# Modulation products of chunks 20 to 43 taken two chunks at a time, as 128-row by 1024-column pieces, with new counters and a new schedule

A Trainium2 kernel in raw Bass, reviewed for correctness before it was run.

## The reference

~~~python
import jax, jax.numpy as jnp
from jax import lax
import numpy as np
D_MODEL = 2048
BATCH = 1
SEQ = 256
DEPTH = 2
HEAD_DIM = 128
N_HEADS = D_MODEL // HEAD_DIM
N_SB_HEADS = N_HEADS // 2
N_FOX_HEADS = N_HEADS - N_SB_HEADS
Q_BLOCK = 128
POOL_WINDOWS = (2, 4, 8, 16)
N_POOL_GROUPS = len(POOL_WINDOWS)
POOL_GROUP = D_MODEL // N_POOL_GROUPS
D_FF = ((int(8 * D_MODEL / 3) + 255) // 256) * 256
CONV_WIDTH = 3
N_MOD = 6
EPS = 1e-6
N_ATTN_LAYERS = (DEPTH + 1) // 2
N_POOL_LAYERS = DEPTH // 2
kernel_name = "stickbreak_fox_pool_convffn_adaln"
def rms_norm(x, gain):
    xf = x.astype(jnp.float32)
    y = xf * lax.rsqrt(jnp.mean(xf * xf, axis=-1, keepdims=True) + EPS)
    return (y * gain.astype(jnp.float32)).astype(x.dtype)
def modulate(h, shift, scale):
    return h * (1.0 + scale[:, None, :]) + shift[:, None, :]
def attention_mixer(h, w_in, b_forget, w_out):
    B, S, D = h.shape
    proj = h @ w_in
    qkv = proj[..., :3 * D].reshape(B, S, 3, N_HEADS, HEAD_DIM)
    q = qkv[:, :, 0].transpose(0, 2, 1, 3)
    k = qkv[:, :, 1].transpose(0, 2, 1, 3)
    v = qkv[:, :, 2].transpose(0, 2, 1, 3)
    f_logit = proj[..., 3 * D:].astype(jnp.float32) + b_forget.astype(jnp.float32)
    F = jnp.cumsum(jax.nn.log_sigmoid(f_logit), axis=1).transpose(0, 2, 1)
    nb = S // Q_BLOCK
    q_blocks = q.reshape(B, N_HEADS, nb, Q_BLOCK, HEAD_DIM).transpose(2, 0, 1, 3, 4)
    F_blocks = F.reshape(B, N_FOX_HEADS, nb, Q_BLOCK).transpose(2, 0, 1, 3)
    starts = jnp.arange(nb, dtype=jnp.int32) * Q_BLOCK
    s_idx = jnp.arange(S)
    v_sb, v_fx = v[:, :N_SB_HEADS], v[:, N_SB_HEADS:]
    scale = HEAD_DIM ** -0.5
    def block(args):
        qb, Fq, start = args
        t_idx = start + jnp.arange(Q_BLOCK)
        z = jnp.einsum('bhqd,bhkd->bhqk', qb, k).astype(jnp.float32) * scale
        z_sb, z_fx = z[:, :N_SB_HEADS], z[:, N_SB_HEADS:]
        strict = s_idx[None, :] < t_idx[:, None]
        log_rest = jnp.where(strict, jax.nn.log_sigmoid(-z_sb), 0.0)
        log_after = lax.cumsum(log_rest, axis=3, reverse=True) - log_rest
        w_sb = jnp.where(strict, jnp.exp(jax.nn.log_sigmoid(z_sb) + log_after), 0.0)
        o_sb = jnp.einsum('bhqk,bhkd->bhqd', w_sb.astype(v.dtype), v_sb)
        causal = s_idx[None, :] <= t_idx[:, None]
        logits = z_fx + Fq[..., :, None] - F[:, :, None, :]
        p = jax.nn.softmax(jnp.where(causal, logits, -jnp.inf), axis=-1)
        o_fx = jnp.einsum('bhqk,bhkd->bhqd', p.astype(v.dtype), v_fx)
        return jnp.concatenate([o_sb, o_fx], axis=1)
    out = lax.map(block, (q_blocks, F_blocks, starts))
    out = out.transpose(1, 0, 3, 2, 4).reshape(B, S, D)
    return out @ w_out
def pool_mixer(h, w_pool, pool_scale):
    B, S, D = h.shape
    hf = h.astype(jnp.float32).reshape(B, S, N_POOL_GROUPS, POOL_GROUP)
    cs = jnp.cumsum(hf, axis=1)
    pos = jnp.arange(S)
    diffs = []
    for g, w in enumerate(POOL_WINDOWS):
        c_g = cs[:, :, g]
        lagged = jnp.pad(c_g, ((0, 0), (w, 0), (0, 0)))[:, :S]
        count = jnp.minimum(pos + 1, w).astype(jnp.float32)[None, :, None]
        diffs.append((c_g - lagged) / count - hf[:, :, g])
    d = jnp.stack(diffs, axis=2).astype(h.dtype)
    y = jnp.einsum('bsgc,gce->bsge', d, w_pool).reshape(B, S, D)
    return y * pool_scale
def conv_ffn(h, w_up, conv_w, conv_b, w_down):
    S = h.shape[1]
    u = h @ w_up
    up = jnp.pad(u, ((0, 0), (CONV_WIDTH - 1, 0), (0, 0)))
    y = conv_b
    for i in range(CONV_WIDTH):
        y = y + up[:, i:i + S] * conv_w[i]
    a, g = jnp.split(y, 2, axis=-1)
    return (jax.nn.silu(g) * a) @ w_down
def setup_inputs(seed: int = 0) -> dict:
    key = jax.random.key(seed)
    ks = jax.random.split(key, 16)
    n = jax.random.normal
    D, F2 = D_MODEL, 2 * D_FF
    return {
        "x": n(ks[0], (BATCH, SEQ, D), jnp.float32),
        "c": n(ks[1], (BATCH, D), jnp.float32),
        "w_mod": n(ks[2], (DEPTH, D, N_MOD * D), jnp.float32) * (0.5 * D ** -0.5),
        "b_mod": n(ks[3], (DEPTH, N_MOD * D), jnp.float32) * 0.02,
        "norm_gain": 1.0 + 0.1 * n(ks[4], (DEPTH, 2, D), jnp.float32),
        "w_attn_in": n(ks[5], (N_ATTN_LAYERS, D, 3 * D + N_FOX_HEADS), jnp.float32) * D ** -0.5,
        "b_forget": jax.random.uniform(ks[6], (N_ATTN_LAYERS, N_FOX_HEADS), jnp.float32, 1.0, 4.0),
        "w_attn_out": n(ks[7], (N_ATTN_LAYERS, D, D), jnp.float32) * D ** -0.5,
        "w_pool": n(ks[8], (N_POOL_LAYERS, N_POOL_GROUPS, POOL_GROUP, POOL_GROUP), jnp.float32) * POOL_GROUP ** -0.5,
        "pool_scale": 1.0 + 0.1 * n(ks[9], (N_POOL_LAYERS, D), jnp.float32),
        "w_up": n(ks[10], (DEPTH, D, F2), jnp.float32) * D ** -0.5,
        "conv_w": n(ks[11], (DEPTH, CONV_WIDTH, F2), jnp.float32) * CONV_WIDTH ** -0.5,
        "conv_b": n(ks[12], (DEPTH, F2), jnp.float32) * 0.02,
        "w_down": n(ks[13], (DEPTH, D_FF, D), jnp.float32) * D_FF ** -0.5,
        "final_gain": 1.0 + 0.1 * n(ks[14], (D,), jnp.float32),
    }
def reference(x, c, w_mod, b_mod, norm_gain, w_attn_in, b_forget, w_attn_out, w_pool, pool_scale,
              w_up, conv_w, conv_b, w_down, final_gain):
    cond = jax.nn.silu(c)
    for l in range(DEPTH):
        mod = cond @ w_mod[l] + b_mod[l]
        sh1, sc1, g1, sh2, sc2, g2 = jnp.split(mod, N_MOD, axis=-1)
        h = modulate(rms_norm(x, norm_gain[l, 0]), sh1, sc1)
        i = l // 2
        if l % 2 == 0:
            y = attention_mixer(h, w_attn_in[i], b_forget[i], w_attn_out[i])
        else:
            y = pool_mixer(h, w_pool[i], pool_scale[i])
        x = x + g1[:, None, :] * y
        h = modulate(rms_norm(x, norm_gain[l, 1]), sh2, sc2)
        x = x + g2[:, None, :] * conv_ffn(h, w_up[l], conv_w[l], conv_b[l], w_down[l])
    return rms_norm(x, final_gain)
_drawn_inputs = setup_inputs
def setup_inputs(seed=0):
    import zlib
    import numpy as np
    out = dict(_drawn_inputs(seed))
    spreads = {}
    factors = {'conv_b': 7.199}
    for name, (base, spread) in spreads.items():
        noise = np.random.default_rng([zlib.crc32(name.encode()), seed]).standard_normal(out[name].shape)
        drawn = base * np.exp(spread * noise) if base else spread * noise
        out[name] = __import__('jax').numpy.asarray(drawn.astype(out[name].dtype))
    for name, factor in factors.items():
        out[name] = (out[name] * factor).astype(out[name].dtype)
    return out
~~~

## The kernel before

This version passed the check below.

Parts that the change does not touch are left out, as marked.

~~~python
from contextlib import ExitStack
import concourse.bass as bass
from concourse import mybir
ALU = mybir.AluOpType
ACT = mybir.ActivationFunctionType
F32 = mybir.dt.float32
F32R = mybir.dt.float32r
AX_X = mybir.AxisListType.X
P = 128
NEG = -1.0e30
EPS = 1e-6
ds = bass.ds
def decoder_trunk(nc, x, c, w_mod, b_mod, norm_gain, w_attn_in, b_forget, w_attn_out, w_pool,
                  pool_scale, w_up, conv_w, conv_b, w_down, final_gain, out):
    _, SEQ, D = x.shape
    LAYERS = w_mod.shape[0]
    F2 = w_up.shape[2]
    FF = F2 // 2
    NF = b_forget.shape[1]
    HD = 128
    QT = SEQ // P
    KT = D // P
    FT = FF // P
    FT2 = 2 * FT
    assert SEQ == 256 and D == 2048 and LAYERS == 2 and NF == 8 and FT == 44
    SCALE = float(HD) ** -0.5
    NH = D // HD
    NSB = NH - NF
    UNIT_K, UNIT_N = 4, 512
    Q_QKV, Q_OUT, Q_UP, Q_DOWN = 12, 4, 2 * FT // 4, FT // 4
    QUAD_OUT = Q_QKV
    QUAD_FFN = [Q_QKV + Q_OUT, Q_QKV + Q_OUT + Q_UP + Q_DOWN + 1]
    QUAD_POOL = QUAD_FFN[1] - 1
    QUADS = QUAD_FFN[1] + Q_UP + Q_DOWN
    UNITS = 4 * QUADS
    START = 24
    H0 = START
    BLOCKS = [(0, 4), (4, 4), (8, 3)]
    G_OUT = Q_QKV
    G_FFN = [G_OUT + 4, G_OUT + 4 + 2 * 11 + 12 + 4]
    G_POOL = G_FFN[1] - 4
    CHUNKS = w_mod.shape[2] // 512
    SH1, SC1, G1, SH2, SC2, G2 = [16 * n for n in range(6)]
    with ExitStack() as ctx:
        def sb(name, shape, dt=F32):
            return ctx.enter_context(nc.sbuf_tensor(name, shape, dt))
        def sem(name):
            return ctx.enter_context(nc.semaphore(name))
# ... lines 49 to 89 left out
        ps = ctx.enter_context(nc.psum_tensor("ps", [P, 8, 512], F32))
# ... lines 91 to 100 left out
        K_OF, Q_OF, V_OF = (kT, k1, kT, k3), (qT, q1, qT, qT), (vv, v1, vv, vv)
# ... lines 102 to 114 left out
        GAIN, PSC, FGAIN = 16, 80, 96
# ... lines 116 to 123 left out
        def extra(c_all, j):
            return isinstance(c_all, int) and 2 <= c_all < 8 and j >= 5
        def mod_landing(c_all, j):
            if isinstance(c_all, int) and c_all < 2:
                return (early_landed[4 * c_all + j - 4], 16) if j >= 4 else (mod_landed[j], 16 * c_all + 16)
# ... lines 129 to 135 left out
            return mod_landed[j % 4], 32 * c_all + 16 * (j // 4) - 16
        def gate_bank(c_all):
            return 4 if c_all >= 44 else (4, 5, 6, 4)[c_all % 4]
        def bank_tile(g2, t):
# ... lines 140 to 144 left out
        ROWS = [112, 96, 96] + [FT2] * 8
        XD = [0, 0, 24, 32, 56]
        T_BANKS = {1: ((2, 3), (4, 5), (6, 7), (2, 3)), 2: ((4, 5), (6, 7), (4, 5), (6, 7)),
                   3: ((4, 5), (6, 7), (4, 5), (6, 7))}
        GATE_BANKS = {0: (4, 5, 6, 4), 1: (4, 5, 6, 7), 2: (4, 5, 6, 7)}
# ... lines 150 to 160 left out
        prm_ready = sem("prm_ready")
        x_t = sem("x_transposed")
        x_copied = sem("x_copied")
        cond_s = sem("cond_silu")
        hi_ready = sem("hi_ready")
        lo_ready = sem("lo_ready")
        sub_used = sem("sub_used")
        bank0_free = sem("bank0_free")
        bank1_free = sem("bank1_free")
        mod_first = sem("mod_first")
        mod_acc = sem("mod_acc")
        mod_added = sem("mod_added")
        mod_red = sem("mod_reduced")
        mod_ready = sem("mod_ready")
        col_ready = sem("col_ready")
        sq_ready = sem("sq_ready")
        rn_ready = sem("rn_ready")
        xn0_ready = sem("xn0_ready")
        xn_dve = sem("xn_dve")
        xn_act = sem("xn_act")
        x_done = sem("x_done")
        gps_ready = sem("gps_ready")
        gate_fill = sem("gate_fill")
        gate_bias = sem("gate_bias_landed")
        gate_ready = sem("gate_ready")
# ... lines 186 to 221 left out
        SCHED = {}
# ... lines 223 to 233 left out
        ORDER = {"z": 0, "c": 1, "o": 2}
        for v in SCHED.values():
            v.sort(key=lambda s: (ORDER[s[0]], s[1]))
        ALLOC = {}
# ... lines 238 to 271 left out
        OUT_UNITS = [(0, 0), (0, 1), (0, 2), (1, 0), (1, 1), (1, 2), (0, 3), (1, 3)] + \
# ... lines 273 to 276 left out
        CH_MLP = 20
        COST = {"z": (1.0, 0.65), "c": (0.55, 1.08), "o": (0.35, 0.65)}
        COST_F = {"z": (1.9, 1.55), "c": (0.45, 0.33), "o": (0.35, 0.65)}
        FREE = {}
# ... lines 281 to 286 left out
        MOD_AT = {pos: [] for pos in range(POS0, 64)}
# ... lines 288 to 298 left out
        MOD_SUM = {}
# ... lines 300 to 304 left out
        assert sorted(MOD_SUM[p] for p in MOD_SUM) == [MOD_SUM[p] for p in sorted(MOD_SUM)]
        mod_sum_at = MOD_SUM.get
        SUM_INSIDE = (31, 38)
        def o_before(pos):
            return sum(1 for q in SCHED if q < pos for s in SCHED[q] if s[0] == "o")
        MODS = {pos: 8 + sum(1 for p in range(pos) if mod_sum_at(p) is not None) for pos in range(64)}
        STEPS = []
        for g0, n in BLOCKS:
            STEPS += [5.76 - 2.45, 5.76 - 2.45, 5.76 - 2.45, 5.76 - 2.45 - 3.1,
                      5.76 - 2.45, 5.76 - 2.45, 5.76 - 2.45, 5.76 - 2.45 - 6.1] * n
            STEPS += ([5.44 - 2.45] * (n - 1) + [5.44 - 2.45 - 2.4]) * 4
        STEPS[0:3] = [0.0] * 3
        WORK = ([0.0] + [1.33] * 6 + [2.2]) * (44 - CH_MLP)
        MLP_AT, MLP_SUM = {}, {}
        share, spent, room = sum(WORK) / sum(STEPS[:124]), 0.0, 0.01
        for u, free in enumerate(STEPS):
            room += share * free
            MLP_AT[u] = []
            while u > 2 and len(WORK) > 0 and spent + WORK[0] <= room:
                spent += WORK.pop(0)
                n = 8 * (44 - CH_MLP) - len(WORK) - 1
                MLP_AT[u].append((CH_MLP + n // 8, n % 8))
                if n % 8 == 7:
                    MLP_SUM[max([u + 2] + [v + 1 for v in MLP_SUM])] = CH_MLP + n // 8
        assert len(WORK) == 0 and max(MLP_SUM) < len(STEPS)
        def mlp_step(quad, j):
            return 4 * (quad - QUAD_FFN[0]) + j
        DOWN = [(0, 0), (0, 1), (0, 2), (1, 0), (1, 1), (1, 2), (0, 3), (1, 3)] +             [(cg, ks) for cg in (2, 3) for ks in range(4)]
        DOWN_RES = {6: 0, 7: 1, 11: 2, 15: 3}
        LAST_DOWN = [(0, 0), (0, 1), (1, 0), (1, 1), (0, 2), (1, 2),
                     (2, 0), (2, 1), (2, 2), (3, 0), (3, 1), (3, 2)]
        LAST_RES = {4: 0, 5: 1, 8: 2, 11: 3}
        C_IDENT, C_ONES = 2, 3
        C_MASKS = C_ONES + 6 + 2 + 6
        C_POOL = C_MASKS + sum(1 + (2 << gr) - 1 + 4 + 2 for gr in range(4))
        block = ctx.enter_context(nc.Block())
        @block.sync
        def _(sp):
# ... lines 343 to 355 left out
            def load(q, j, src):
                if isinstance(q, int) and q == 0:
                    sp.wait_ge(mod_acc, (22, 24, 26, 34)[j])
                    if j >= 2:
                        sp.wait_ge(x_t, 8)
                elif isinstance(q, int) and 4 * q + j < START + 4:
                    u = 4 * q + j - 4
                    if u == 2:
                        sp.wait_ge(mod_acc, 50)
                    if u % 6 >= 3:
                        sp.wait_ge(lo_ready, split_at(u // 4, u % 4)[0] + 2)
# ... lines 367 to 427 left out
        def _(pool):
# ... lines 429 to 432 left out
            def select(t, cmp, fill, base, cm, step):
                pool.wait_ge(consts, steps[0])
                const(pool.affine_select(out=t, in_=t, compare_op=cmp, fill=fill, base=base,
                                         pattern=[[step, t.shape[-1]]], channel_multiplier=cm))
            def land(l, c_l, j, slot, landed):
                pool.dma_start(slot, w_mod[l, 256 * j:256 * j + 256, ds(512 * c_l, 512)]
                               .rearrange("(k p) n -> p k n", p=P)).then_inc(landed, 16)
            def early_piece(c_all, c_l, j):
                if isinstance(c_all, int) and c_all == 2 or j in (0, 4):
                    if j < 5:
                        piece(0, c_all, c_l, j)
                        return
                    pool.wait_ge(prm_t, 3)
                else:
                    pool.wait_ge(mod_acc, 14 * c_all + 2 * j - 14)
                land(0, c_l, j, mod_slot(2, j), extra_landed[j - 5] if j >= 5 else mod_landed[j])
            def piece(l, c_all, c_l, j):
                if j < 4:
                    if not (isinstance(c_all, int) and c_all == 0):
                        pool.wait_ge(mod_acc, 14 * c_all + 2 * j - 6)
                elif j == 4:
                    pool.wait_ge(mod_first, 2 * c_all + 2)
                else:
                    pool.wait_ge(mod_acc, 14 * c_all + 2 * j - 8)
                land(l, c_l, j, mraw[:, j % 4], mod_landed[j % 4])
            def pieces(l, c0, c1):
                with pool.Fori(c0, c1) as i:
                    for j in range(8):
                        piece(l, i + l * CHUNKS, i, j)
            def first_piece(c_all, j):
                if c_all and j == 0:
                    pool.wait_ge(mod_first, 2 * c_all)
                elif c_all and j < 4:
                    pool.wait_ge(mod_acc, 14 * c_all + 2 * j - 14)
                land(0, first_chunk(c_all), j, mod_slot(c_all, j),
                     early_landed[4 * c_all + j - 4] if j >= 4 and c_all < 2 else mod_landed[j])
            for j in range(2):
                first_piece(0, j)
            const(pool.memset(ident[:, :], 0.0))
            select(ident[:, :], ALU.not_equal, 1.0, 0, 1, -1)
            assert steps[0] == C_IDENT
            for j in range(2, 8):
# ... lines 475 to 499 left out
            def pool_matrix(gr, part):
                w = 2 << gr
                if part == 0:
                    const(pool.memset(pmat[:, gr, :], 1.0 / w))
                    for t in range(w - 1):
                        pool.wait_ge(consts, steps[0])
                        const(pool.memset(pmat[:, gr, t:t + 1], 1.0 / (t + 1)))
                elif part < 3:
# ... lines 508 to 510 left out
                else:
                    for c0 in (0, 256):
                        pool.wait_ge(consts, steps[0])
                        const(pool.tensor_tensor(pmat[:, gr, c0:c0 + P], pmat[:, gr, c0:c0 + P], ident[:, :],
                                                 ALU.subtract))
            pieces(0, 8, 9)
            for gr in range(4):
                for j in range(8):
                    piece(0, 9 + gr, 9 + gr, j)
                    if j % 2:
                        pool_matrix(gr, j // 2)
            assert steps[0] == C_POOL
            pieces(0, 13, CHUNKS)
            pieces(1, 0, CHUNKS)
        @block.tensor
        def _(pe):
            mm = nc.tensor.matmul
            def sub(q, j, h, k, last_half, first, act_hi, act_lo, g2):
                low, s0 = split_at(q, j)
                pe.wait_ge(lo_ready, low + h + 1)
                s = (s0 + h) % 4
                for kk in range(2):
                    for t in range(4):
                        o = bank_tile(g2, t)
                        wh, wl = (w[:, s, kk, t * P:(t + 1) * P] for w in (w_hi, w_lo))
                        ah, al = act_hi[:, k + kk, :], act_lo[:, k + kk, :]
# ... lines 537 to 602 left out
                pe.wait_ge(bank0_free, g - 1)
                pe.wait_ge(bank1_free, g - 1)
            def mod_sum(c_all, a, o_written):
                pe.wait_ge(mod_added, c_all + 1)
                if not (isinstance(c_all, int) and c_all == 0):
                    pe.wait_ge(mod_ready, c_all)
                if o_written:
                    pe.wait_ge(o_lo, o_written)
                for t in range(4):
                    i = mm(ps[:, 7, 256 + t:257 + t], macc[:, a, 0, t * P:(t + 1) * P], ones[:, 0:1],
                           start=True, stop=True)
                i.then_inc(mod_red, 1)
            def mod_flip(c_all, a):
                pe.wait_ge(mod_added, c_all + 1)
                pe.wait_ge(mod_ready, c_all)
                for t in range(4):
                    i = nc.tensor.transpose(ps[:, 7, t * P:(t + 1) * P], macc[:, a, 0, t * P:(t + 1) * P], ident[:, :])
                i.then_inc(mod_red, 1)
            def gate_sum(c_all, a):
                pe.wait_ge(mod_added, c_all + 1)
                pe.wait_ge(mod_ready, c_all)
                mm(ps[:, gate_bank(c_all), :], ones[:, :], macc[:, a, 0, :],
                   start=True, stop=True).then_inc(mod_red, 1)
            def gate_rows(nth, col):
                for cg, bank in enumerate(GATE_BANKS[nth]):
                    if bank in GATE_BANKS[nth][:cg]:
                        pe.wait_ge(gate_ready, 4 * nth + 1)
                    for t in range(4):
                        i = mm(ps[:, bank, t * P:(t + 1) * P], col(4 * cg + t).to_broadcast([P, P]), ident[:, :],
                               start=True, stop=True)
                    i.then_inc(gate_fill, 1)
            def transposes(n, c):
# ... lines 635 to 644 left out
                elif n == 1 and c == 2:
                    pe.wait_ge(mod_ready, CH_MLP)
                for p in range(2):
                    for t in range(2):
# ... lines 649 to 654 left out
            pe.wait_ge(s_c, 16)
            nc.tensor.transpose(ps[:, 7, 0:KT], prow[0:KT, 0:P], ident[0:KT, 0:KT]).then_inc(c_t, 1)
            pe.wait_ge(xn0_ready, 2)
            for b in range(8):
# ... lines 659 to 676 left out
            def scores(n):
                pe.wait_ge(bank1_free, max(3 * (n // 4) + 2, 6))
                if ALLOC[("z", n)] >= 3:
                    pe.wait_ge(att_free, ALLOC[("z", n)] - 2)
# ... lines 681 to 711 left out
            def head_out(n, mods_written):
# ... lines 713 to 721 left out
                pe.wait_ge(mod_ready, mods_written)
                pe.wait_ge(bank1_free, max(3 * (n // 4) + 3, 6))
                w = weights_buf(n)
                va, vb = (V_OF[n // 4][:, a, (n % 4) * HD:(n % 4 + 1) * HD] for a in range(QT))
# ... lines 726 to 796 left out
            for n, (cg, ks) in enumerate(OUT_UNITS):
                pos = 48 + n
                if n == 6:
                    pe.wait_ge(mod_ready, 12)
                    pe.wait_ge(att_free, len(ALLOC))
                    pe.wait_ge(o_lo, NH)
                    gate_rows(0, lambda k: mods[:, G1 + k:G1 + k + 1])
                attention_steps(pos)
                if ks == 0:
                    group_slot_free(G_OUT + cg)
                pe.wait_ge(o_lo, 4 * (ks + 1))
                unit_tok(QUAD_OUT + n // 4, n % 4, 4 * ks, ks == 0, ks == 3, g_hi, g_lo, cg % 2)
            group_slot_free(G_OUT + 5)
            transposes(1, 0)
            transposes(1, 1)
            def mlp_first():
                q, g, nm = QUAD_FFN[0], G_FFN[0], 1
                def chunk_sum(quad, j):
                    c = MLP_SUM.get(mlp_step(quad, j))
                    if c is not None and c < 24:
                        gate_sum(c, (c + 1) % 2)
                    elif c is not None:
                        mod_flip(c, (c + 1) % 2)
                for g0, n in BLOCKS:
                    for i in range(n):
                        first = i == g0 == 0
                        for half in range(2):
                            group_slot_free(g + 2 * i + half)
                            if first and half:
                                pe.wait_ge(t_ready, KT * nm + KT)
                            for ks in range(4):
                                chunk_sum(q + 2 * i + half, ks)
                                unit(q + 2 * i + half, ks, 4 * ks, ks == 0, ks == 3, h_hi, h_lo, half,
                                     h_need=KT * nm)
                                if first and half == 0 and ks < 2:
# ... lines 832 to 852 left out
            def mlp_second():
                q, g = QUAD_FFN[1], G_FFN[1]
                for block, (g0, n) in enumerate(BLOCKS):
                    for i in range(n):
                        first = i == g0 == 0
                        for half in range(2):
# ... lines 859 to 861 left out
                            if block == 0 and i and half:
                                pe.wait_ge(mod_ready, 44 + i)
                            if block == 1 and i == half == 0:
                                pe.wait_ge(mod_ready, 48)
                            for ks in range(4):
                                if block == 0 and i and half == 0 and ks == 2:
# ... lines 868 to 895 left out
            pe.wait_ge(t_ready, 2 * KT)
            pe.wait_ge(mod_ready, 44)
            gate_rows(1, lambda k: gps[:, k:k + 1])
            group_slot_free(G_POOL + 1)
# ... lines 900 to 932 left out
        def _(act):
            def A(o, i, f, **kw):
                return nc.scalar.activation(o, i, f, **kw)
            def split(q, j):
                act.wait_ge(raw_landed[j % 4], 16 * (q + j // 4 + 1))
                for h in range(2):
                    if slots_used(q, j, h) is not None:
                        act.wait_ge(sub_used, slots_used(q, j, h))
                    A(w_hi[:, (split_at(q, j)[1] + h) % 4, :, :],
                      raw[:, j % 4, h * 1024:(h + 1) * 1024].rearrange("p (k n) -> p k n", k=2),
                      ACT.Copy).then_inc(hi_ready, 1)
            def first_products(c_all, a, red):
                act.wait_ge(*mod_landing(c_all, 0))
                if red is not None:
                    act.wait_ge(mod_red, red)
                for kk in range(2):
                    A(macc[:, a, kk, :], mraw[:, 0, kk, :], ACT.Copy,
                      scale=cond[:, kk:kk + 1]).then_inc(mod_first, 1)
            def squares(n, cg):
                for a in range(QT):
                    if n == 0:
                        act.wait_ge(s_x, 16)
                    else:
                        act.wait_ge(x_done, XD[n] + 2 * cg + a + 1)
                        act.wait_ge(sq_ready, 8 * n + 2 * cg + a - 1)
                    A(raw[:, 2 + a, 512 * cg:512 * cg + 512] if n == 0 else junk[:, a, :],
                      x_tok[:, a, 512 * cg:512 * cg + 512], ACT.Square,
                      accum_out=ssq[:, n, a, cg:cg + 1]).then_inc(sq_ready, 1)
            def root(n):
                act.wait_ge(ms_ready, n + 1)
                A(nrm[:, n, 2, :], nrm[:, n, 1, :], ACT.Sqrt).then_inc(rt_ready, 1)
            def sqrt_table():
                A(scrap[:, :], ones[:, 0:1], ACT.Sqrt)
            def gate_copy(nth, cg):
                row = grow_out if nth == 0 else grow_mlp
                act.wait_ge(gate_fill, 4 * nth + cg + 1)
                A(row[:, 512 * cg:512 * cg + 512], ps[:, GATE_BANKS[nth][cg], :], ACT.Copy).then_inc(gate_ready, 1)
            def normalized(n, c):
                if c >= 2:
                    act.wait_ge(x_t, 8 * n + 2 * c - 2)
                A(xn[:, c % 2, 1, :], x_tok[:, 1, 512 * c:512 * c + 512], ACT.Copy,
                  scale=nrm[:, n, 3, 1:2]).then_inc(xn_act, 1)
            def modulate(n, tiles=range(KT)):
                for t in tiles:
                    act.wait_ge(t_ready, n * KT + t + 1)
                    A(h_hi[:, t, :], tmpn[:, t % 4, :] if n else xnT[:, t, :], ACT.Copy).then_inc(hhi_ready, 1)
            act.wait_ge(c_t, 1)
            A(cond[:, :], ps[:, 7, 0:KT], ACT.Silu).then_inc(cond_s, 1)
            act.wait_ge(cond_s, 1)
            first_products(0, 1, None)
# ... lines 983 to 986 left out
            for a in range(QT):
                act.wait_ge(sq_ready, 8)
                A(xn_first[:, a, :], x_tok[:, a, :], ACT.Copy, scale=nrm[:, 0, 3, a:a + 1]).then_inc(xn0_ready, 1)
            first_products(1, 0, None)
            for b in range(8):
                act.wait_ge(x_t, b + 1)
                A(xnT[:, 2 * b:2 * b + 2, :].rearrange("p a n -> p (a n)"), ps[:, b % 4, :],
                  ACT.Copy).then_inc(x_copied, 1)
            for b, (n0, n1) in enumerate(((0, 4), (4, 8), (8, 11))):
                act.wait_ge(prm_t, b + 1)
# ... lines 997 to 1000 left out
            def part_copy(pos):
# ... lines 1002 to 1004 left out
                for b in range(2):
                    A(dst[:, at + 512 * b:at + 512 * b + 512], ps[:, 2 * "kqv".index(kind) + b, :], ACT.Copy,
                      scale=SCALE if kind == "q" else 1.0).then_inc(part_out, 1)
            def start_split(pos):
                split(pos // 4, pos % 4)
# ... lines 1010 to 1023 left out
            def softplus_tail(n):
# ... lines 1025 to 1029 left out
                act.wait_ge(sb_act, 2 * n + 1)
                A(L, L, ACT.Exp, scale=-1.0).then_inc(sb_act, 1)
                act.wait_ge(sb_act, 2 * n + 2)
                A(L, L, ACT.Ln, bias=1.0).then_inc(l_ready, 1)
# ... lines 1034 to 1049 left out
            def head_hi(n):
                act.wait_ge(o_done, n + 1)
                A(g_hi[:, n, :], out_bank(n), ACT.Copy).then_inc(o_hi, 1)
            def attention_steps(pos):
                if pos == 22:
                    act.wait_ge(f_dve, 1)
                    A(fg[:, 1], fg[:, 0], ACT.Abs).then_inc(f_act, 1)
                    act.wait_ge(f_act, 1)
                    A(fg[:, 2], fg[:, 1], ACT.Exp, scale=-1.0).then_inc(f_act, 1)
                    act.wait_ge(f_act, 2)
                    A(fg[:, 3], fg[:, 2], ACT.Ln, bias=1.0).then_inc(f_act, 1)
# ... lines 1061 to 1071 left out
            for pos in range(POS0, 64):
# ... lines 1073 to 1085 left out
                if g is not None:
# ... lines 1087 to 1093 left out
                    for b, bank_free in enumerate((bank0_free, bank1_free)):
                        A(dst[:, 512 * b:512 * b + 512], ps[:, 2 * (g % 2) + b, :], ACT.Copy,
                          scale=SCALE if kind == "q" else 1.0).then_inc(bank_free, 1)
                n = pos - 48
                if n in (6, 7, 11):
# ... lines 1099 to 1126 left out
            def pool_evict(u):
# ... lines 1128 to 1132 left out
                else:
                    act.wait_ge(x_t, 2 * 8 + 2 * u + 6)
                A(zs[:, u % 2, 0, :], ps[:, 2 * (u % 2), :], ACT.Copy).then_inc(bank0_free, 1)
            def conv_last_tap(l, used, dst, first_tile, slot, need):
                act.wait_ge(sub_used, used)
                act.wait_ge(gg_ready, need)
                for t in range(4):
                    A(dst[:, t, :], bank_tile(slot, t), ACT.Identity,
                      scale=prm[:, ds(first_tile + CWcol(l, 2) + t, 1)],
                      bias=prm[:, ds(first_tile + CBcol(l) + t, 1)]).then_inc(conv_act, 1)
            def mlp_first():
                q, g = QUAD_FFN[0], G_FFN[0]
                def chunk_first(quad, j):
                    for c, p in MLP_AT[mlp_step(quad, j)]:
                        if p == 0:
                            first_products(c, (c + 1) % 2, c - 1)
                def chunk_columns(quad, j):
                    c = MLP_SUM.get(mlp_step(quad, j))
                    if c is not None and c >= 24:
                        act.wait_ge(mod_red, c + 1)
                        for t in range(4):
                            i = A(ps[:, 7, t * P:(t + 1) * P], ps[:, 7, t * P:(t + 1) * P], ACT.Copy,
                                  accum_out=colsum[:, c % 2, t:t + 1])
                        i.then_inc(col_ready, 1)
                for g0, n in BLOCKS:
                    for i in range(n):
                        for half in range(2):
                            for ks in range(4):
# ... lines 1161 to 1174 left out
                        for b in range(2):
                            act.wait_ge(gg_ready, 2 * (g0 + i) + b + 2)
                            A(g_hi[:, 4 * i + 2 * b:4 * i + 2 * b + 2, :], yg[:, 2 * b:2 * b + 2, :],
                              ACT.Copy).then_inc(ghi_ready, 1)
                    q += 2 * n
                    g += 2 * n
# ... lines 1181 to 1197 left out
            def low_copy(used, bank, groups):
# ... lines 1199 to 1201 left out
                for b in range(2):
                    A(low[:, 2 * b:2 * b + 2, :], ps[:, bank + 2 * b:bank + 2 * b + 2, SEQ:2 * SEQ],
                      ACT.Copy).then_inc(low_out, 1)
            def last_tap(dst, first_tile, g, need):
                act.wait_ge(gg_ready, need)
# ... lines 1207 to 1215 left out
            def gated_hi(p, i):
                for b in range(2):
                    act.wait_ge(gg_ready, 2 * (11 + p) + b + 2)
                    A(g_hi[:, 4 * i + 2 * b:4 * i + 2 * b + 2, :], yg[:, 2 * b:2 * b + 2, :],
                      ACT.Copy).then_inc(ghi_ready, 1)
            def mlp_second():
                q, g = QUAD_FFN[1], G_FFN[1]
# ... lines 1223 to 1276 left out
        def _(dve):
            V = nc.vector
# ... lines 1279 to 1287 left out
                    if slots_used(q, j, h) is not None:
                        dve.wait_ge(sub_used, slots_used(q, j, h))
                    s = (s0 + h) % 4
                    V.tensor_tensor(w_lo[:, s, :, :],
                                    raw[:, j % 4, h * 1024:(h + 1) * 1024].rearrange("p (k n) -> p k n", k=2),
                                    w_hi[:, s, :, :].bitcast(F32), ALU.subtract).then_inc(lo_ready, 1)
            def piece(c_all, j, a):
                if j:
                    dve.wait_ge(*mod_landing(c_all, j))
                    for kk in range(2):
                        k = 2 * j + kk
                        if j == 1:
                            dve.wait_ge(mod_first, 2 * c_all + kk + 1)
                        else:
                            dve.wait_ge(mod_acc, 14 * c_all + k - 3)
                        V.scalar_tensor_tensor(macc[:, a, kk, :], mod_slot(c_all, j)[:, kk, :], cond[:, k:k + 1],
                                               macc[:, a, kk, :], ALU.mult, ALU.add).then_inc(mod_acc, 1)
                if j == 7:
                    dve.wait_ge(mod_acc, 14 * c_all + 14)
                    V.tensor_tensor(macc[:, a, 0, :], macc[:, a, 0, :], macc[:, a, 1, :],
                                    ALU.add).then_inc(mod_added, 1)
            def mod_bias(c_all, l, c_l):
                dve.wait_ge(mod_red, c_all + 1)
                V.tensor_tensor(mods[:, ds(4 * c_l + 96 * l, 4)], ps[:, 7, 256:260],
                                prm[:, ds(P * (1 + l) + 4 * c_l, 4)], ALU.add).then_inc(mod_ready, 1)
            def gate_row(c_all):
                cg = c_all % 4
                dve.wait_ge(mod_red, c_all + 1)
                dve.wait_ge(gate_bias, 16 if c_all < 24 else 32)
                V.tensor_tensor(grow_mlp[:, 512 * cg:512 * cg + 512], ps[:, gate_bank(c_all), :],
                                grow_mlp[:, 512 * cg:512 * cg + 512], ALU.add).then_inc(mod_ready, 1)
            def norm_stats(n):
                dve.wait_ge(sq_ready, 8 * n + 8)
                step(V.reduce_sum(nrm[:, n, 0, :], ssq[:, n, :, :], AX_X))
                V.tensor_scalar(nrm[:, n, 1, :], nrm[:, n, 0, :], 1.0 / D, EPS, ALU.mult, ALU.add).then_inc(ms_ready, 1)
            def norm_rstd(n):
                dve.wait_ge(rt_ready, n + 1)
                V.reciprocal(nrm[:, n, 3, :], nrm[:, n, 2, :]).then_inc(rn_ready, 1)
                dve.wait_ge(rn_ready, n + 1)
            def norm_gain_vec(n, k0=0, k1=KT):
                l, m = n // 2, n % 2
                dve.wait_ge(mod_ready, k1 // 2 if n == 0 else 24 * l + (20 if m else 8))
                sc = 96 * l + (SC2 if m else SC1)
                step(V.tensor_scalar(amul[:, n, k0:k1], mods[:, sc + k0:sc + k1], 1.0, None, ALU.add))
                step(V.tensor_tensor(amul[:, n, k0:k1], amul[:, n, k0:k1],
                                     prm[:, GAIN + KT * n + k0:GAIN + KT * n + k1], ALU.mult))
            def normalized(n, c):
                if c >= 2:
                    dve.wait_ge(x_t, 8 * n + 2 * c - 2)
                V.tensor_scalar(xn[:, c % 2, 0, :], x_tok[:, 0, 512 * c:512 * c + 512], nrm[:, n, 3, 0:1], None,
                                ALU.mult).then_inc(xn_dve, 1)
            def shift_at(n):
                return 96 * (n // 2) + (SH2 if n % 2 else SH1)
            def scaled(n, t):
# ... lines 1342 to 1351 left out
                V.tensor_scalar(dst, src, amul[:, n, t:t + 1], mods[:, shift_at(n) + t:shift_at(n) + t + 1],
                                ALU.mult, ALU.add).then_inc(t_ready, 1)
            def h_rest(n, t):
                dve.wait_ge(t_ready, n * KT + t + 1)
# ... lines 1356 to 1364 left out
            def residual(g, used, slot, row, col, gates, before):
# ... lines 1366 to 1369 left out
                for a in range(QT):
                    V.tensor_tensor(gated[:, a, :], ps[:, 2 * slot + a, :], row[:, ds(col, 512)],
                                    ALU.mult).then_inc((bank0_free, bank1_free)[a], 1)
                for a in range(QT):
                    dve.wait_ge((bank0_free, bank1_free)[a], g + 1)
                    V.tensor_tensor(x_tok[:, a, ds(col, 512)], x_tok[:, a, ds(col, 512)], gated[:, a, :],
                                    ALU.add).then_inc(x_done, 1)
            def part_add(pos):
                hg, kind, ks = qkv_unit(pos)
# ... lines 1379 to 1384 left out
                for b in range(2):
                    done = part_out if pos < 18 else (bank0_free, bank1_free)[b]
                    V.scalar_tensor_tensor(dst[:, 512 * b:512 * b + 512], ps[:, 2 * slot + b, :],
                                           SCALE if kind == "q" else 1.0, kept[:, 512 * b:512 * b + 512],
                                           ALU.mult, ALU.add).then_inc(done, 1)
            def start_split(pos):
                split(pos // 4, pos % 4)
# ... lines 1392 to 1453 left out
            def take_flipped(n):
                dve.wait_ge(cum_done, n + 1)
                dve.wait_ge(o_done, max(n - 3, NSB))
                V.tensor_copy(weights_buf(n), att_bank(("c", n))).then_inc(att_free, 1)
            def head_lo(n):
# ... lines 1459 to 1461 left out
            def attention_steps(pos):
# ... lines 1463 to 1469 left out
                if pos == 23:
                    dve.wait_ge(f_act, 3)
                    V.scalar_tensor_tensor(nls[:, :, :], fg[:, 0], 0.0, fg[:, 3],
                                           ALU.max, ALU.add).then_inc(f_dve, 1)
                if pos == 25:
                    dve.wait_ge(f_done, 2)
# ... lines 1476 to 1531 left out
            def gate_product(p):
                for b in range(2):
                    dve.wait_ge(silu_done, 2 * p + b + 1)
                    V.tensor_tensor(yg[:, 2 * b:2 * b + 2, :], yg[:, 2 * b:2 * b + 2, :],
                                    ya[:, 2 * b:2 * b + 2, :], ALU.mult).then_inc(gg_ready, 1)
            def gated_lo(p, i):
                for b in range(2):
                    dve.wait_ge(ghi_ready, 2 * p + b + 1)
                    V.tensor_tensor(g_lo[:, 4 * i + 2 * b:4 * i + 2 * b + 2, :], yg[:, 2 * b:2 * b + 2, :],
                                    g_hi[:, 4 * i + 2 * b:4 * i + 2 * b + 2, :].bitcast(F32),
                                    ALU.subtract).then_inc(glo_ready, 1)
            def mlp_first():
                q, g = QUAD_FFN[0], G_FFN[0]
                gates, before = 4, 8
                def chunk_pieces(quad, j):
                    for c, p in MLP_AT[mlp_step(quad, j)]:
                        piece(c, p, (c + 1) % 2)
                def chunk_bias(quad, j):
                    c = MLP_SUM.get(mlp_step(quad, j) - 1)
                    if c is not None and c < 24:
                        gate_row(c)
                    elif c is not None:
                        dve.wait_ge(col_ready, c - 23)
                        at = P * (1 + c // CHUNKS) + 4 * (c % CHUNKS)
                        V.tensor_tensor(mods[:, 96 + 4 * (c - 24):96 + 4 * (c - 24) + 4], colsum[:, c % 2, :],
                                        prm[:, at:at + 4], ALU.add).then_inc(mod_ready, 1)
                for g0, n in BLOCKS:
                    for i in range(n):
                        for half in range(2):
# ... lines 1561 to 1576 left out
                    if g0 == 0:
                        dve.wait_ge(mod_ready, 24)
                    if n == 4:
                        for i in range(2):
# ... lines 1581 to 1590 left out
                    else:
                        for u in range(12):
                            chunk_pieces(q, u)
                            if u == 8:
                                dve.wait_ge(mod_ready, 24 + 12)
                                V.tensor_tensor(gps[:, :], mods[:, 96 + G1:96 + G1 + KT], prm[:, PSC:PSC + KT],
                                                ALU.mult).then_inc(gps_ready, 1)
                                norm_gain_vec(2)
                            if u < 11:
# ... lines 1600 to 1604 left out
            def low_add(groups, bank):
                for b in range(2):
                    dve.wait_ge(low_out, 2 * groups + b + 1)
                    V.tensor_tensor(low[:, 2 * b:2 * b + 2, :], ps[:, bank + 2 * b:bank + 2 * b + 2, 0:SEQ],
                                    low[:, 2 * b:2 * b + 2, :], ALU.add).then_inc((bank0_free, bank1_free)[b], 1)
            def earlier_taps(dst, first_tile, c0, g):
                for b in range(2):
# ... lines 1612 to 1732 left out
_INS = ["x", "c", "w_mod", "b_mod", "norm_gain", "w_attn_in", "b_forget", "w_attn_out", "w_pool",
        "pool_scale", "w_up", "conv_w", "conv_b", "w_down", "final_gain"]
def kernel(**inputs):
# ... lines 1736 to 1741 left out
    for name in _INS:
        a = np.ascontiguousarray(inputs[name])
        arrays[f"in_{name}"] = a
        args.append(nc.dram_tensor(f"in_{name}", a.shape, mb.dt.from_np(a.dtype), kind="ExternalInput").ap())
    shape = tuple(inputs["x"].shape)
    args.append(nc.dram_tensor("out_0", shape, mb.dt.from_np(np.dtype("float32")), kind="ExternalOutput").ap())
# ... lines 1748 to 1751 left out
~~~

## The change

The modulation chunks computed under the first MLP (20 to 43) are grouped into twelve pairs. Each weight piece becomes 128 rows by 1024 columns, so one ScalarE copy and fifteen VectorE multiply-adds fill both halves of a `macc` buffer. The closing add of the two partial rows disappears and there are a quarter as many start instructions. Two new semaphores, `pair_first` and `pair_acc`, count the pair work, and chunks 44 to 47 keep the old form with their counters rebased by `since`.

~~~diff
--- before.py
+++ after.py
@@ -169,8 +169,10 @@
         bank1_free = sem("bank1_free")
         mod_first = sem("mod_first")
         mod_acc = sem("mod_acc")
         mod_added = sem("mod_added")
+        pair_first = sem("pair_first")
+        pair_acc = sem("pair_acc")
         mod_red = sem("mod_reduced")
         mod_ready = sem("mod_ready")
         col_ready = sem("col_ready")
         sq_ready = sem("sq_ready")
@@ -313,21 +315,33 @@
             STEPS += [5.76 - 2.45, 5.76 - 2.45, 5.76 - 2.45, 5.76 - 2.45 - 3.1,
                       5.76 - 2.45, 5.76 - 2.45, 5.76 - 2.45, 5.76 - 2.45 - 6.1] * n
             STEPS += ([5.44 - 2.45] * (n - 1) + [5.44 - 2.45 - 2.4]) * 4
         STEPS[0:3] = [0.0] * 3
-        WORK = ([0.0] + [1.33] * 6 + [2.2]) * (44 - CH_MLP)
+        WORK = ([0.0] + [1.33] * 15) * ((44 - CH_MLP) // 2)
         MLP_AT, MLP_SUM = {}, {}
         share, spent, room = sum(WORK) / sum(STEPS[:124]), 0.0, 0.01
         for u, free in enumerate(STEPS):
             room += share * free
             MLP_AT[u] = []
             while u > 2 and len(WORK) > 0 and spent + WORK[0] <= room:
                 spent += WORK.pop(0)
                 n = 8 * (44 - CH_MLP) - len(WORK) - 1
-                MLP_AT[u].append((CH_MLP + n // 8, n % 8))
-                if n % 8 == 7:
-                    MLP_SUM[max([u + 2] + [v + 1 for v in MLP_SUM])] = CH_MLP + n // 8
+                MLP_AT[u].append((n // 16, n % 16))
+                if n % 16 == 15:
+                    for odd in range(2):
+                        MLP_SUM[max([u + 2] + [v + 2 for v in MLP_SUM])] = CH_MLP + n // 16 * 2 + odd
         assert len(WORK) == 0 and max(MLP_SUM) < len(STEPS)
+        PAIRS = (44 - CH_MLP) // 2
+        def pair_rows(c):
+            return macc[:, ((c - CH_MLP) // 2 + 1) % 2, (c - CH_MLP) % 2, :]
+        def pair_whole(i):
+            return macc[:, (i + 1) % 2].rearrange("p k n -> p (k n)")
+        def pair_slot(p):
+            return mraw[:, p % 4].rearrange("p k n -> p (k n)")
+        def pair_landing(i, p):
+            return mod_landing(CH_MLP + 2 * i + p // 8, p % 8)
+        def since(c_all):
+            return c_all - 2 * PAIRS if isinstance(c_all, int) and c_all >= 44 else c_all
         def mlp_step(quad, j):
             return 4 * (quad - QUAD_FFN[0]) + j
         DOWN = [(0, 0), (0, 1), (0, 2), (1, 0), (1, 1), (1, 2), (0, 3), (1, 3)] +             [(cg, ks) for cg in (2, 3) for ks in range(4)]
         DOWN_RES = {6: 0, 7: 1, 11: 2, 15: 3}
@@ -458,8 +472,32 @@
             def pieces(l, c0, c1):
                 with pool.Fori(c0, c1) as i:
                     for j in range(8):
                         piece(l, i + l * CHUNKS, i, j)
+            def pair_piece(l, i, c_l, p):
+                if p >= 4:
+                    if p == 4:
+                        pool.wait_ge(pair_first, i + 1)
+                    else:
+                        pool.wait_ge(pair_acc, 15 * i + (p - 4))
+                elif isinstance(i, int) and i == 0:
+                    pool.wait_ge(mod_acc, 14 * CH_MLP + 2 * p - 6)
+                else:
+                    pool.wait_ge(pair_acc, 15 * i + (p - 3))
+                pool.dma_start(pair_slot(p), w_mod[l, P * p:P * p + P, ds(512 * c_l, 1024)]
+                               ).then_inc(mod_landed[p % 4], 16)
+            def late_piece(c_l, j):
+                n = c_l + CHUNKS - 2 * PAIRS
+                if j >= 4:
+                    if j == 4:
+                        pool.wait_ge(mod_first, 2 * n + 2)
+                    else:
+                        pool.wait_ge(mod_acc, 14 * n + 2 * j - 8)
+                elif n == CH_MLP:
+                    pool.wait_ge(pair_acc, 15 * PAIRS + j - 3)
+                else:
+                    pool.wait_ge(mod_acc, 14 * n + 2 * j - 6)
+                land(1, c_l, j, mraw[:, j % 4], mod_landed[j % 4])
             def first_piece(c_all, j):
                 if c_all and j == 0:
                     pool.wait_ge(mod_first, 2 * c_all)
                 elif c_all and j < 4:
@@ -519,10 +557,18 @@
                     piece(0, 9 + gr, 9 + gr, j)
                     if j % 2:
                         pool_matrix(gr, j // 2)
             assert steps[0] == C_POOL
-            pieces(0, 13, CHUNKS)
-            pieces(1, 0, CHUNKS)
+            pieces(0, 13, CH_MLP)
+            for i in range(2):
+                for p in range(16):
+                    pair_piece(0, i, CH_MLP + 2 * i, p)
+            with pool.Fori(2, PAIRS) as i:
+                for p in range(16):
+                    pair_piece(1, i, 2 * i - 4, p)
+            for c_l in range(20, CHUNKS):
+                for j in range(8):
+                    late_piece(c_l, j)
         @block.tensor
         def _(pe):
             mm = nc.tensor.matmul
             def sub(q, j, h, k, last_half, first, act_hi, act_lo, g2):
@@ -611,16 +657,22 @@
                 for t in range(4):
                     i = mm(ps[:, 7, 256 + t:257 + t], macc[:, a, 0, t * P:(t + 1) * P], ones[:, 0:1],
                            start=True, stop=True)
                 i.then_inc(mod_red, 1)
-            def mod_flip(c_all, a):
-                pe.wait_ge(mod_added, c_all + 1)
+            def mod_flip(c_all):
+                pe.wait_ge(pair_acc, 15 * ((c_all - CH_MLP) // 2 + 1))
                 pe.wait_ge(mod_ready, c_all)
                 for t in range(4):
-                    i = nc.tensor.transpose(ps[:, 7, t * P:(t + 1) * P], macc[:, a, 0, t * P:(t + 1) * P], ident[:, :])
+                    i = nc.tensor.transpose(ps[:, 7, t * P:(t + 1) * P], pair_rows(c_all)[:, t * P:(t + 1) * P],
+                                            ident[:, :])
                 i.then_inc(mod_red, 1)
+            def pair_gate_sum(c_all):
+                pe.wait_ge(pair_acc, 15 * ((c_all - CH_MLP) // 2 + 1))
+                pe.wait_ge(mod_ready, c_all)
+                mm(ps[:, gate_bank(c_all), :], ones[:, :], pair_rows(c_all),
+                   start=True, stop=True).then_inc(mod_red, 1)
             def gate_sum(c_all, a):
-                pe.wait_ge(mod_added, c_all + 1)
+                pe.wait_ge(mod_added, since(c_all) + 1)
                 pe.wait_ge(mod_ready, c_all)
                 mm(ps[:, gate_bank(c_all), :], ones[:, :], macc[:, a, 0, :],
                    start=True, stop=True).then_inc(mod_red, 1)
             def gate_rows(nth, col):
@@ -813,11 +865,11 @@
                 q, g, nm = QUAD_FFN[0], G_FFN[0], 1
                 def chunk_sum(quad, j):
                     c = MLP_SUM.get(mlp_step(quad, j))
                     if c is not None and c < 24:
-                        gate_sum(c, (c + 1) % 2)
+                        pair_gate_sum(c)
                     elif c is not None:
-                        mod_flip(c, (c + 1) % 2)
+                        mod_flip(c)
                 for g0, n in BLOCKS:
                     for i in range(n):
                         first = i == g0 == 0
                         for half in range(2):
@@ -947,8 +999,12 @@
                     act.wait_ge(mod_red, red)
                 for kk in range(2):
                     A(macc[:, a, kk, :], mraw[:, 0, kk, :], ACT.Copy,
                       scale=cond[:, kk:kk + 1]).then_inc(mod_first, 1)
+            def pair_start(i):
+                act.wait_ge(*pair_landing(i, 0))
+                act.wait_ge(mod_red, max(CH_MLP + 2 * i - 2, CH_MLP - 1))
+                A(pair_whole(i), pair_slot(0), ACT.Copy, scale=cond[:, 0:1]).then_inc(pair_first, 1)
             def squares(n, cg):
                 for a in range(QT):
                     if n == 0:
                         act.wait_ge(s_x, 16)
@@ -1142,11 +1198,11 @@
                       bias=prm[:, ds(first_tile + CBcol(l) + t, 1)]).then_inc(conv_act, 1)
             def mlp_first():
                 q, g = QUAD_FFN[0], G_FFN[0]
                 def chunk_first(quad, j):
-                    for c, p in MLP_AT[mlp_step(quad, j)]:
+                    for i, p in MLP_AT[mlp_step(quad, j)]:
                         if p == 0:
-                            first_products(c, (c + 1) % 2, c - 1)
+                            pair_start(i)
                 def chunk_columns(quad, j):
                     c = MLP_SUM.get(mlp_step(quad, j))
                     if c is not None and c >= 24:
                         act.wait_ge(mod_red, c + 1)
@@ -1296,17 +1352,26 @@
                     dve.wait_ge(*mod_landing(c_all, j))
                     for kk in range(2):
                         k = 2 * j + kk
                         if j == 1:
-                            dve.wait_ge(mod_first, 2 * c_all + kk + 1)
+                            dve.wait_ge(mod_first, 2 * since(c_all) + kk + 1)
                         else:
-                            dve.wait_ge(mod_acc, 14 * c_all + k - 3)
+                            dve.wait_ge(mod_acc, 14 * since(c_all) + k - 3)
                         V.scalar_tensor_tensor(macc[:, a, kk, :], mod_slot(c_all, j)[:, kk, :], cond[:, k:k + 1],
                                                macc[:, a, kk, :], ALU.mult, ALU.add).then_inc(mod_acc, 1)
                 if j == 7:
-                    dve.wait_ge(mod_acc, 14 * c_all + 14)
+                    dve.wait_ge(mod_acc, 14 * since(c_all) + 14)
                     V.tensor_tensor(macc[:, a, 0, :], macc[:, a, 0, :], macc[:, a, 1, :],
                                     ALU.add).then_inc(mod_added, 1)
+            def pair_step(i, p):
+                if p:
+                    dve.wait_ge(*pair_landing(i, p))
+                    if p == 1:
+                        dve.wait_ge(pair_first, i + 1)
+                    else:
+                        dve.wait_ge(pair_acc, 15 * i + p - 1)
+                    V.scalar_tensor_tensor(pair_whole(i), pair_slot(p), cond[:, p:p + 1], pair_whole(i),
+                                           ALU.mult, ALU.add).then_inc(pair_acc, 1)
             def mod_bias(c_all, l, c_l):
                 dve.wait_ge(mod_red, c_all + 1)
                 V.tensor_tensor(mods[:, ds(4 * c_l + 96 * l, 4)], ps[:, 7, 256:260],
                                 prm[:, ds(P * (1 + l) + 4 * c_l, 4)], ALU.add).then_inc(mod_ready, 1)
@@ -1543,10 +1608,10 @@
             def mlp_first():
                 q, g = QUAD_FFN[0], G_FFN[0]
                 gates, before = 4, 8
                 def chunk_pieces(quad, j):
-                    for c, p in MLP_AT[mlp_step(quad, j)]:
-                        piece(c, p, (c + 1) % 2)
+                    for i, p in MLP_AT[mlp_step(quad, j)]:
+                        pair_step(i, p)
                 def chunk_bias(quad, j):
                     c = MLP_SUM.get(mlp_step(quad, j) - 1)
                     if c is not None and c < 24:
                         gate_row(c)
~~~

## The check

The check is the build for the chip, then a run in the instruction-level simulator with its race detector on. The run must end, and the outputs must be finite and agree with the reference within bounds. The ways it can end:

A. it passes
B. a data race: two accesses to the same memory (SBUF, PSUM or DRAM) that nothing orders, a PSUM bank conflict among them
C. a semaphore race: a wait that different increments can meet, or an increment or clear that is not ordered with a wait and can change what the wait sees
D. deadlock or hang: instructions wait on each other for ever, whether the build finds the cycle, the simulator stops, or the run times out
E. NaN or inf turns up in an output or on the way
F. wrong values: finite, but they differ from the reference by more than the check allows
G. a read of memory that was never written or still holds another tile's data, or an access out of bounds
H. the build refuses the kernel: no space, an operand or instruction that the hardware rules do not allow, or a check of the builder such as low-precision accumulation
I. the chip stops the program with an error

## The review, before the run

**Layout.** The old piece put row `256j + 128kk + p` against `cond[:, 2j+kk]`. The new piece loads rows `P*p` onward and uses `cond[:, p:p+1]`, which is the same pairing. A pair's 1024 columns fill `macc[:, a]` flattened, so `pair_rows(c)` with `(c - CH_MLP) % 2` picks the right 512 columns. The layer-1 column is `2*i - 4`: pair 2 starts at chunk 0 and pair 11 ends at chunk 19. The late loop covers 20 to 23. Every slice stays within 12288 columns.

**`mraw` slots.** Piece p of pair i leaves `pair_acc` at 15i+p.
- For p>4 the refill waits for 15i+p-4, which is the previous user of that slot. For p=4 it waits for `pair_first`.
- For p<4 it waits for 15i+p-3, which is the previous pair's piece 12+p.
- Pair 0 waits for `mod_acc` 274+2p, which is chunk 19's piece p+4.
- Chunk 44 waits for `pair_acc` 177+j, which is pair 11's piece 12+j.

No slot is refilled early, and each `mod_landed` semaphore has one DMA in flight.

**Landing counts.** A pair adds 4×16 to each `mod_landed`, as two old chunks did. `pair_landing` maps p to chunk p//8 and piece p%8, so thresholds agree, and chunk 44 resumes at the old numbers.

**`macc` reuse.** Pair i uses buffer (i+1)%2.
- Pair 0 waits for `mod_red` 19, so chunk 18 has been read. Pair 1 waits for 20, so chunk 19 has been read.
- Pair i≥2 waits for 18+2i, which is the second chunk of pair i-2.
- Chunk 44 on buffer 1 needs pair 10 read (42), and the old c-1 rule gives 43. Chunk 45 on buffer 0 needs 44 and gets 44.

**Counters after the gap.** Chunks 0 to 19 leave `mod_first` 40, `mod_acc` 280 and `mod_added` 20. Chunk 44 with `since` = 20 waits for 41 and 42, then 280+k-3, then 294, then `mod_added` 21. `late_piece` uses n=20 likewise. `mod_red` and `mod_ready` still advance once per chunk.

**Schedule.** `WORK` has 192 entries costing 239.4, and `sum(STEPS[:124])` is about 266.2, so the share is about 0.90.
- Pair 0 ends at step 13, with sums at steps 15 and 17. Pair 1 ends at step 22, with sums at 24 and 26.
- Chunk 23's bias runs at VectorE step 27, before `dve.wait_ge(mod_ready, 24)` that follows step 31.
- The last piece falls at step 123, with sums at 125 and 127 and the last bias at 128. This satisfies `max(MLP_SUM) < len(STEPS)`, which is 132.
- The wait for 36 at u == 8 needs only chunk 35, which is far earlier.

**Deadlock.** ScalarE's `pair_start(i)` needs piece 12 of pair i-1. At most about 2.98 of work is released per step and pieces 13 to 15 cost 3.99, so piece 12 falls in an earlier step. The `mod_red` it needs comes from a PE sum four steps after pair i-2 ended, and pairs are at least seven steps apart. A last piece, the next start and the next first accumulate can share a step, but the old schedule did that at step 13 too.

**PSUM.** The gate sums use banks 4, 5, 6, 4. Chunk 23's return to bank 4 waits for `mod_ready` 23, after chunk 20 was consumed. Flips in bank 7 wait for `mod_ready` c, after ScalarE's in-place pass and the bias add. `gate_rows(1, …)` still waits for 44.

**Operands and numerics.** `pair_start` writes all 1024 columns before any read, so nothing uninitialised is read. A single fp32 chain of 16 terms replaces two of 8. `scalar_tensor_tensor` reads SBUF starting at partition 0, in one quadrant, and no PSUM rule is touched.

**Least trusted place.** The elided last-down loops and the layer-1 MLP: a stale `mod_acc` or `mod_first` threshold for chunks 44 to 47, or a step that skips `chunk_bias`, would hang. The visible users are all rebased, and the later tail (bias at step 128 rather than about 126) still leaves three steps.

Chances: A 86%, B 3%, C 2%, D 5%, E 0.5%, F 1.5%, G 0.5%, H 1%, I 0.5%.

Forecast: A

## The result

The version passed the check. It also gave the right result on a Trainium2 chip.

## An earlier try

An earlier version of this change deadlocked:

~~~text
DeadlockException: Deadlock detected!
simulate(): machine quiescent with 11 timeline(s) still parked — deadlock:
  core 0 I-1469: parked on SemWait { wait: SyncWait { sync_type: semaphore, id: 139, ant_name: Some("pair_acc"), wait_mode: sem_ge_imm, wait_value: Some(19), wait_reg: None }, receive_overhead_ns: 8 }
  core 0 I-15996: parked on SemWait { wait: SyncWait { sync_type: semaphore, id: 132, ant_name: Some("sub_used"), wait_mode: sem_ge_imm, wait_value: Some(161), wait_reg: None }, receive_overhead_ns: 8 }
  core 0 I-15998: parked on DeviceAcquire { device: Engine { engine: Activation, component: WAIT_STAGE }, role: OTHER, parts: DeviceParts { mask: 65535, mode: 0 } }
  core 0 I-16000: parked on DeviceAcquire { device: Engine { engine: Activation, component: WAIT_STAGE }, role: OTHER, parts: DeviceParts { mask: 65535, mode: 0 } }
  core 0 I-19964: parked on SemWait { wait: SyncWait { sync_type: semaphore, id: 130, ant_name: Some("hi_ready"), wait_mode: sem_ge_imm, wait_value: Some(141), wait_reg: None }, receive_overhead_ns: 11 }
[cut]
~~~

From that version to this one:

~~~diff
--- before.py
+++ after.py
@@ -322,19 +322,19 @@
         for u, free in enumerate(STEPS):
             room += share * free
             MLP_AT[u] = []
             while u > 2 and len(WORK) > 0 and spent + WORK[0] <= room:
                 spent += WORK.pop(0)
                 n = 8 * (44 - CH_MLP) - len(WORK) - 1
                 MLP_AT[u].append((n // 16, n % 16))
                 if n % 16 == 15:
                     for odd in range(2):
-                        MLP_SUM[max([u + 2] + [v + 1 for v in MLP_SUM])] = CH_MLP + n // 16 * 2 + odd
+                        MLP_SUM[max([u + 2] + [v + 2 for v in MLP_SUM])] = CH_MLP + n // 16 * 2 + odd
         assert len(WORK) == 0 and max(MLP_SUM) < len(STEPS)
         PAIRS = (44 - CH_MLP) // 2
         def pair_rows(c):
             return macc[:, ((c - CH_MLP) // 2 + 1) % 2, (c - CH_MLP) % 2, :]
         def pair_whole(i):
             return macc[:, (i + 1) % 2].rearrange("p k n -> p (k n)")
         def pair_slot(p):
             return mraw[:, p % 4].rearrange("p k n -> p (k n)")
         def pair_landing(i, p):
~~~

## Which parts matter

Each of these was run through the same check:

- the change without its part at lines 1306 to 1548 (from `dve.wait_ge(mod_acc, 14 * c_all + 14)`) of the kernel before: was refused by the build ("IndexError: slice (Some(16), Some(17), None) for dimension 1 is out of range [0, 16] for [128, 16] /   line 1759, in _: mlp_first() /   line 1622, in mlp_first: chunk_pieces(q + 2 * i, j)")

## Why

**Spacing of the two sums of a pair.** This is the place the runs decide. The earlier try had `v + 1` where this version has `[v + 2 for v in MLP_SUM]`, and nothing else differs. It deadlocked, and this version passes.

In code order on TensorE, each step calls `chunk_sum` before `unit`. A sum waits with `pe.wait_ge(mod_ready, c_all)`, so it needs the previous chunk's bias. On VectorE, that bias runs one step after its sum, by `MLP_SUM.get(mlp_step(quad, j) - 1)`.

The schedule ends pair 0 at step 13, so chunk 20 is summed at step 15 and biased at VectorE step 16.
- With `v + 1`, chunk 21's sum stands at TensorE step 16. It waits for VectorE's step 16 before TensorE may run that step's `unit`.
- With `v + 2`, it stands at step 17, and TensorE step 16 waits for no bias.

The trace fits this. A wait for `pair_acc` 19 (15 + 4) is unmet. Pool has such a wait before pair 1's piece 8, and its wait for 18, before piece 7, stands ahead of it in code order; if the parked wait is Pool's, 18 had been reached. The schedule puts pair 1's piece 3, which makes 18, at step 14, and piece 4 at step 17, so VectorE stopped in between.

The other parked waits shown are `sub_used` 161, with ScalarE instructions queued behind that wait, and `hi_ready` 141. ScalarE's `split` waits on `sub_used` before it adds to `hi_ready`. The likely cycle is therefore:
- TensorE waits for the bias, which VectorE holds.
- VectorE is held earlier in its own code by a split that needs `hi_ready`.
- ScalarE waits for `sub_used`, which later TensorE units release.

No TensorE entry is among the lines shown. The increment of `sub_used`, VectorE's wait on `hi_ready` and the order of split and bias inside a VectorE step are left out of the code. That much is inference.

The old `v + 1` was harmless. A chunk cost 10.18 and a step released at most about 3.04, so chunk ends lay at least three steps apart. Only pairs make the second term of the `max` bind.

**`macc` reuse.** `act.wait_ge(mod_red, max(CH_MLP + 2 * i - 2, CH_MLP - 1))` gives 19 for pair 0 (chunk 18 read) and 20 for pair 1 (chunk 19 read). For later pairs it gives 18+2i, the second chunk of pair i-2. With one less, this wait alone would not cover rows that TensorE has to read (not run).

**`mraw` reuse.** Piece p ≥ 5 waits for `15 * i + (p - 4)`, which counts the reader of piece p-4. Piece 4 waits for `pair_first`, because ScalarE reads piece 0. The next pair's piece p < 4 waits for piece 12+p of the pair before. A lower threshold could refill a slot still being read (not run).

**Rebased counters.** Chunks 0 to 19 leave `mod_first` 40, `mod_acc` 280 and `mod_added` 20. `since(44)` = 20 continues exactly there. Without it, chunk 44 would wait for `mod_first` 89, which never comes (not run alone).

**The run with a part left out.** It restored the old `chunk_pieces`, which calls `piece` with schedule entries up to 15. Piece 8 gives k = 16, outside `cond`'s 16 columns, and the build refused it. This shows that schedule and consumer must change together. Because the build stopped there, it says nothing about the other waits in that range.

## On a chip

A simulator pass covers the engine timings it simulated, and a chip may interleave the engines and DMAs differently. Here the version also gave the right result on a Trainium2 chip, and the new refill waits give each `mod_landed` semaphore one piece in flight at a time, which the Trainium skill's "DMA: Bandwidth & Descriptors" page asks for. How many chip runs were made is not shown.

## The review in hindsight

The forecast was right. The slot, buffer and counter arithmetic that supports it is sound, above all the refill thresholds and the rebasing to 20.

There is a real gap in the deadlock paragraph. It checks ScalarE's `pair_start` and the shared steps, but not TensorE's own wait for `mod_ready` against the step in which VectorE makes the bias. That wait appears only under PSUM: "Flips in bank 7 wait for `mod_ready` c, after ScalarE's in-place pass and the bias add." There it is treated as protection of the bank, not as something that can hold TensorE.

The review computed the sums at steps 15 and 17 without saying why they must not be 15 and 16, although the diff changes `v + 1` to `v + 2`. Placing sum at s, bias at s+1 and the next sum at s+1 side by side would have shown, before any run, the meeting inside one step that `v + 2` avoids.

The least trusted place was given as chunks 44 to 47 and the left-out loops. The earlier try shows that the spacing inside a pair was a tight number.

## What to carry to other kernels

When work is grouped so that two results come due together, check again every schedule constant that used to be slack. A spacing of one step, harmless while results came at least three steps apart, deadlocked here once it began to bind.
For each wait placed at a step, find the step at which the other engine produces the value and what that engine must pass first. Two engines meeting inside one step can close a cycle through a third engine's buffers.
When a schedule's entries change meaning, change every consumer with it.
